# A change to a kernel

A Trainium2 kernel in raw Bass. Each change is traced through the code before it is run; then its result is given, and at the end why.

## The inputs

From the reference program:

~~~python
D_MODEL = 1024
BATCH = 1
SEQ = 512
DEPTH = 4
N_MIXERS = 4
EPS = 1e-6
CONV_WIDTH = 1024
CONV_K = 3
FOX_HEADS = 8
FOX_HEAD_DIM = 128
FOX_WIDTH = FOX_HEADS * FOX_HEAD_DIM
Q_BLOCK = 128
GDN_HEADS = 8
GDN_HEAD_DIM = 128
GDN_WIDTH = GDN_HEADS * GDN_HEAD_DIM
GDN_CONV_K = 4
GDN_CHUNK = 64
SWA_HEADS = 16
SWA_KV_HEADS = 4
SWA_GROUP = SWA_HEADS // SWA_KV_HEADS
SWA_HEAD_DIM = 64
SWA_WIDTH = SWA_HEADS * SWA_HEAD_DIM
SWA_KV_WIDTH = SWA_KV_HEADS * SWA_HEAD_DIM
WINDOW = 128
ROPE_THETA = 10000.0
N_CONV_LAYERS = (DEPTH + 3) // 4
N_FOX_LAYERS = (DEPTH + 2) // 4
N_GDN_LAYERS = (DEPTH + 1) // 4
N_SWA_LAYERS = DEPTH // 4
DEPTH_2 = 1
N_MEM = 256
SB_HEADS = 8
SB_HEAD_DIM = 64
SB_WIDTH = SB_HEADS * SB_HEAD_DIM
ML_HEADS = 4
ML_HEAD_DIM = 128
ML_WIDTH = ML_HEADS * ML_HEAD_DIM
ML_CONV = 4
ML_CHUNK = 128
XA_HEADS = 4
XA_HEAD_DIM = 128
XA_WIDTH = XA_HEADS * XA_HEAD_DIM
N_BRANCH = 3
D_FF = 2816
FF_CONV = 3
IN_TOTAL = sum(IN_SIZES)
_drawn_inputs = setup_inputs
def setup_inputs(seed=0):
    out = dict(first_inputs(seed))
    for name, value in second_inputs(seed + 1).items():
        if name != "x":
            out[name + "_2"] = value
    return out
def setup_inputs(seed=0):
    import zlib
    import numpy as np
    out = dict(_drawn_inputs(seed))
    spreads = {}
    factors = {'swa_sinks': 8.0,
     'g_mix_2': 4.313,
     'ml_conv_b_2': 64.0,
     'ml_b_i_2': 200.0,
     'ml_g_out_2': 34.358,
     'g_mem_2': 8.0,
     'xa_g_q_2': 8.0,
     'xa_g_k_2': 8.0,
     'g_ffn_2': 13.55,
     'ff_conv_b_2': 27.482}
    for name, (base, spread) in spreads.items():
        noise = np.random.default_rng([zlib.crc32(name.encode()), seed]).standard_normal(out[name].shape)
        drawn = base * np.exp(spread * noise) if base else spread * noise
        out[name] = __import__('jax').numpy.asarray(drawn.astype(out[name].dtype))
    for name, factor in factors.items():
        out[name] = (out[name] * factor).astype(out[name].dtype)
    return out
~~~

## The kernel

This version passes the check below. Parts that the changes do not touch are left out, as marked.

~~~python
from contextlib import ExitStack
import numpy as np
import concourse.bass as bass
from concourse import mybir
P = 128
T = 512
D = 1024
NT = T // P
ND = D // P
MEM = 256
FOX_H = GDN_H = 8
ML_H = XA_H = 4
SWA_H, SWA_KV = 16, 4
SB_H = 8
HD = 64
# ... lines 16 to 19 left out
KU = 8
RAW, SPLIT, BANKS = 3, 3, 3
def stream():
    units, tiles = [], {}
    def tile(weight, i, kc, cols, operand, tokens=T, k0=0, tag=None):
        tiles[tag or (weight, i)] = len(tiles)
# ... lines 26 to 28 left out
    def residual(weight):
        for i in range(ND):
            tile(weight, i, ND, P, "y")
    for j in range(ND):
        for part in (1, 2, 0, 3):
# ... lines 34 to 37 left out
        for part in range(4):
# ... lines 39 to 43 left out
        for part in range(4):
# ... lines 45 to 57 left out
        for part in range(4):
            tile("w_ml", part * ML_H + h, ND, P, "xw4")
    for j in range(SB_H // 2):
        for part in range(3):
# ... lines 62 to 81 left out
UNITS, TILES = stream()
LAST_UNIT = {u[9]: n for n, u in enumerate(UNITS)}
# ... lines 84 to 91 left out
NCOL = sum(k for _, k in COL_NAMES)
ROW_NAMES = ["fox_b_f", "gdn_a_log", "gdn_dt_bias", "ml_b_i_2", "ml_b_f_2"]
SM = {"fox": 0, "swa": 32, "xa": 48}
SCORES = {"fox": 0, "swa": 32, "xa": 64}
SCALED = {"fox": 0, "swa": 32, "xa": 40}
VT = {"fox": 0, "swa": 8, "xa": 10, "ml": 12, "sb": 16}
MATS = ["ident", "ones", "mean_d", "mean_h", "upper_incl", "upper", "neg_lower_incl", "neg_ones",
# ... lines 99 to 101 left out
def constants():
# ... lines 103 to 108 left out
    for o in range(P):
        lo = o % HD < half
# ... lines 111 to 128 left out
def block_program(nc, a, out):
    f32, f32r, i32 = mybir.dt.float32, mybir.dt.float32r, mybir.dt.int32
    ALU, ACT, AX = mybir.AluOpType, mybir.ActivationFunctionType, mybir.AxisListType
    mult, add, sub, mx, mn = ALU.mult, ALU.add, ALU.subtract, ALU.max, ALU.min
    with ExitStack() as ctx:
        def sb(name, shape, dt=f32):
            return ctx.enter_context(nc.sbuf_tensor(name, shape, dt))
        sems = {}
        def s(name):
            if name not in sems:
                sems[name] = ctx.enter_context(nc.semaphore(name))
            return sems[name]
# ... lines 141 to 143 left out
        with nc.sbuf_tensor("spare", [P, 8, T], f32) as spare:
            pass
        y8_hi, y8_lo = sb("y8_hi", [P, 4, T], f32r), sb("y8_lo", [P, 4, T], f32r)
        raw = sb("raw", [P, RAW, KU * P])
        w_hi, w_lo = sb("w_hi", [P, SPLIT, KU * P], f32r), sb("w_lo", [P, SPLIT, KU * P], f32r)
        rstd = sb("rstd", [P, T])
        cols, mats = sb("cols", [P, NCOL]), sb("mats", [P, len(MATS), P])
        rows = sb("rows", [8, len(ROW_NAMES)])
# ... lines 152 to 157 stand in the diff
        ps_aux = ctx.enter_context(nc.psum_tensor("ps_aux", [P, T], f32))
        operands = {"y": (y_hi, y_lo), "merged": (xw_hi, xw_lo), "u": (y_hi, y_lo)}
        def carve():
            at = [0]
            def take(*shape):
                n = int(np.prod(shape))
                view = arena[:, at[0]:at[0] + n]
                at[0] += n
                assert at[0] <= ARENA, at[0]
                if len(shape) == 2:
                    view = view.rearrange("p (a b) -> p a b", a=shape[0])
                if len(shape) == 3:
                    view = view.rearrange("p (a b c) -> p a b c", a=shape[0], b=shape[1])
                return view
            return take
# ... lines 173 to 176 left out
        def col(name, i=0, n=P):
            return cols[0:n, COL[name] + i:COL[name] + i + 1]
# ... lines 179 to 185 left out
        SWA_BASE = [0, P, 0, 2 * P]
# ... lines 187 to 189 left out
        rstd_mem = sb("rstd_mem", [P, MEM])
# ... lines 191 to 198 left out
        gdn = dict(q=A(2, T), k=A(2, T), v=A(2, T), z=A(2, T), kb=A(T), qd=A(2, T), DT=A(T), LT=A(T), Tm=A(T), U=A(T),
                   QK=A(T), eG=A(2, T), kd=A(T), beta=A(T), g=A(T), u=A(3 + T), t=A(T), n=A(T),
# ... lines 201 to 207 stand in the diff
        swa["L"].append(sq[:, 1:3, :].rearrange("p a (b c) -> p (a b) c", b=2))
        A = carve()
        mk = A(2 * ND, MEM)
        memx = spare[:, 4:8, :].rearrange("p a (c t) -> p (a c) t", t=MEM)
        kv_end = 2 * ND * MEM
        mem_k, mem_v = mk[:, 0:XA_H, :], mk[:, XA_H:2 * XA_H, :]
        A = carve()
        A(2 * XA_H * MEM)
        ml = dict(q=A(2, T), k=A(2, T), v=A(T), o=A(2, T), u=A(3 + T), t=A(T), m=A(T), nm=A(T), M=A(T), em=A(T),
                  rn=A(T), den=A(T), t2=A(T), ST=A(W4), vt=A(NT, P), gc=A(NT, 4))
        ml.update(g=ml["t2"], ones=ml["rn"], r1=ml["den"])
        A = carve()
        A(2 * XA_H * MEM)
# ... lines 221 to 225 left out
        A(2 * XA_H * MEM)
        xa = dict(q=A(4, T), L=A(NT, MEM), PT=A(2, T), n=A(T), st=A(3, NT))
# ... lines 228 to 231 left out
        A(2 * XA_H * MEM)
        sq2 = A(3, T)
        rstd_final, mix_w = sb("rstd_final", [P, T]), sb("mix_w", [P, ND])
        def tile_of(weight, i):
            return TILES[(weight, i)]
        def bank_read(t):
# ... lines 238 to 243 stand in the diff
        NORM_COL = [("norm_w", 0), ("norm_w", ND), ("norm_w", 2 * ND), ("norm_w", 3 * ND), ("g_mix_2", 0), ("g_ffn_2", 0)]
        X_IN = [("x_in0", 16), ("x_in1", 16), ("x_in2", 32), ("x_in2", 32), ("x_in3", 32), ("x_in3", 32), ("x_in4", 32), ("x_in4", 32)]
        block = ctx.enter_context(nc.Block())
        @block.sync
        def _(sp):
            def weights(n):
                w, i, k0, kc, c = UNITS[n][:5]
                sp.dma_start(raw[:, n % RAW, 0:kc * c], a[w][i][:, k0 * c:(k0 + kc) * c]).then_inc(s(f"w_raw{n % RAW}"), 16)
            for m in range(ND):
                sp.dma_start(x[:, m, :], a["x"][m]).then_inc(s(X_IN[m][0]), 16)
                if m == 0:
                    sp.dma_start(cols[:], a["cols"]).then_inc(s("cols_in"), 16)
                if m in (0, 1, 3):
                    weights((m + 1) // 2)
# ... lines 258 to 261 left out
            for n in range(RAW, len(UNITS)):
                sp.wait_ge(s("w_split"), n - RAW + 1)
                weights(n)
# ... lines 265 to 267 left out
            sp.wait_ge(s("stored"), 16 * ND)
        @block.gpsimd
        def _(pool):
# ... lines 271 to 279 stand in the diff
            def made(name):
                count[name] = count.get(name, 0) + 1
                return count[name]
# ... lines 283 to 285 left out
            def tt(o, p, q, op):
                return dve.tensor_tensor(o, p, q, op)
            def ts(o, p, a1, op0, a2=None, op1=None):
                return dve.tensor_scalar(o, p, a1, a2, op0, op1) if op1 else dve.tensor_scalar(o, p, a1, None, op0)
            def stt(o, p, sc, q, op0, op1):
                return dve.scalar_tensor_tensor(o, p, sc, q, op0, op1)
            lo_done = [0]
# ... lines 293 to 299 stand in the diff
                    subtract(lo_done[0])
            def take(t, ahead=True):
                if ahead:
                    weights(t)
                assert lo_done[0] > LAST_UNIT[t]
                dve.wait_ge(s("unit_done"), LAST_UNIT[t] + 1)
                return ps_lin[:, t % BANKS, :], f"evacuated{t % BANKS}"
            def evac(t, dst, n=P, tokens=T, scale=None, ahead=True):
                ps, freed = take(t, ahead)
                tt(dst, ps[0:n, 0:tokens], (rstd if scale is None else scale)[0:n, 0:tokens], mult).then_inc(s(freed), 1)
                dve.wait_ge(s(freed), reads(t))
            def split(src, hi, lo, ready):
                step(dve.tensor_copy(hi, src))
                tt(lo, src, hi.bitcast(f32), sub).then_inc(s(ready), 1)
                dve.wait_ge(s(ready), made(ready))
            def normed(m, norm):
                name, base = NORM_COL[norm]
                w = mix_w[:, m:m + 1] if norm == 4 else col(name, base + m)
                ts(xw_hi[:, m, :], x[:, m, :], w, mult).then_inc(s("x_ready"), 1)
                dve.wait_ge(s("x_ready"), made("x_ready"))
                stt(xw_lo[:, m, :], x[:, m, :], w, xw_hi[:, m, :].bitcast(f32), mult, sub).then_inc(s("xw_ready"), 1)
                dve.wait_ge(s("xw_ready"), made("xw_ready"))
            def add_square(k, m):
                if k and m:
# ... lines 324 to 334 stand in the diff
                        add_square(norm if norm < 4 else 6, m - 1)
                    if beside:
                        beside(m)
                add_square(norm if norm < 4 else 6, ND - 1)
            def conv_taps(t, u, taps, weight, stride, j, bias=None, signal=None):
# ... lines 340 to 342 left out
                else:
                    step(ts(t, u[:, back:back + T], col(weight, back * stride + j), mult, bias, add))
                for k in range(back):
                    tap = stt(t, u[:, k:k + T], col(weight, k * stride + j), t, mult, add)
# ... lines 347 to 377 left out
            ts(F["r1"][0:8, :], F["r1"][0:8, :], row("fox_b_f", 8), add).then_inc(s("softplus_in"), 1)
            dve.wait_ge(s("softplus_in"), made("softplus_in"))
            dve.wait_ge(s("softplus_out"), 1)
            step(stt(F["r1"][0:8, :], F["r1"][0:8, :], 0.0, F["ab"][0:8, :], mn, sub))
            dve.tensor_tensor_scan(F["c"][0:8, :], F["ones"][0:8, :], F["r1"][0:8, :], 0.0, mult, add).then_inc(s("fox_c"), 1)
            dve.wait_ge(s("fox_c"), made("fox_c"))
            for r in range(FOX_H + 1):
                h = r - 1
                if r < FOX_H:
                    evac(tile_of("fox_w_in", r), F["q"][:, r % 2, :])
                if r == FOX_H:
                    weights(tile_of("fox_w_out", 0))
                if h >= 0:
                    st = F["st"]
                    dve.wait_ge(s("fox_cb"), h + 1)
                    for i in range(NT):
                        n = (i + 1) * P
                        dve.wait_ge(s("sm_scores"), NT * h + i + 1)
                        stt(F["L"][:, i, 0:n], ps_att[:, i, 0:n], FOX_HD ** -0.5, F["cb"][:, 0:n], mult, sub).then_inc(s("fox_scored"), 1)
                        dve.wait_ge(s("fox_scored"), made("fox_scored"))
                        step(tt(blk(F["L"][:, i, :], i), blk(F["L"][:, i, :], i), mat("causal_add"), add))
# ... lines 399 to 401 left out
                if r < FOX_H:
                    evac(tile_of("fox_w_in", 8 + r), F["k"][:, r % 2, :])
                if h >= 0:
                    for i in range(NT):
                        n = (i + 1) * P
                        dve.wait_ge(s("sm_exp"), NT * h + i + 1)
                        step(dve.reciprocal(st[:, 2, i:i + 1], st[:, 1, i:i + 1]))
                        ts(F["L"][:, i, 0:n], F["L"][:, i, 0:n], st[:, 2, i:i + 1], mult).then_inc(s("sm_p"), 1)
# ... lines 410 to 415 stand in the diff
                        dve.tensor_copy(F["PT"][:, j, j * P:], ps_att[:, j, j * P:]).then_inc(s("fox_pt_dve"), 1)
                        dve.wait_ge(s("fox_pt_dve"), made("fox_pt_dve"))
                if r < FOX_H:
                    evac(tile_of("fox_w_in", 24 + r), F["z"][:, r % 2, :])
                if h >= 0:
                    dve.wait_ge(s("sm_out"), h + 1)
                    dve.wait_ge(s("z_silu"), h + 9)
# ... lines 423 to 429 stand in the diff
            step(dve.memset(F["u"][:, 0:3], 0.0))
            step(dve.memset(F["ones"][R8, :], 1.0))
            evac(tile_of("gdn_w_beta", 0), F["r1"][R8, :], n=8)
            dve.wait_ge(s("gdn_tanh"), 1)
            step(ts(F["beta"][R8, :], F["r1"][R8, :], 0.5, mult, 0.5, add))
            evac(tile_of("gdn_w_a", 0), F["r2"][R8, :], n=8)
            ts(F["r2"][R8, :], F["r2"][R8, :], row("gdn_dt_bias", 8), add).then_inc(s("softplus_in"), 1)
            dve.wait_ge(s("softplus_in"), made("softplus_in"))
            dve.wait_ge(s("softplus_out"), 2)
            step(stt(F["r2"][R8, :], F["r2"][R8, :], 0.0, F["r3"][R8, :], mx, add))
            step(ts(F["r2"][R8, :], F["r2"][R8, :], F["ea"][R8, :], mult, -1.0, mult))
            for c in range(NT):
                dve.tensor_tensor_scan(blk(F["g"][R8, :], c), blk(F["ones"][R8, :], c), blk(F["r2"][R8, :], c), 0.0, mult, add).then_inc(s("gdn_cumsum"), 1)
# ... lines 443 to 448 left out
            dve.tensor_copy(F["cols"].rearrange("p a b c -> p (a b c)"), ps_aux[:, 0:4 * NT * 8]).then_inc(s("columns"), 1)
            dve.wait_ge(s("columns"), made("columns"))
            def gdn_tile(r, part):
                t = tile_of("gdn_w_in", part * 8 + r)
                dst = F["qkvz"[part]][:, r % 2, :]
                if part == 3:
                    evac(t, dst, ahead=False)
                    yield
                    weights(t)
# ... lines 458 to 484 left out
            def column(i, h):
                return F["cols"][:, i, :, h:h + 1].to_broadcast([P, NT, P])
            def gdn_decay(h):
                dve.wait_ge(s("gdn_bcG"), h + 1)
                for c in range(NT):
                    stt(blk(F["DT"], c), blk(ps_att[:, 2, :], c), F["cols"][:, 3, c, h:h + 1], mat("before"), add, mn).then_inc(s("gdn_diff"), 1)
                dve.wait_ge(s("gdn_diff"), NT * (h + 1))
            def gdn_head(h, fill):
# ... lines 493 to 504 left out
                if h == GDN_H - 1:
                    weights(tile_of("gdn_w_out", 0))
# ... lines 507 to 515 left out
                U0 = chunks(F["Uc"])
                for top in (0, HD):
                    step(tt(U0[top:top + HD], chunks(F["LT"])[top:top + HD, :, top:top + HD], over_chunks(mat("pairs0_ident")[top:top + HD, 0:HD], HD), mult))
# ... lines 519 to 524 stand in the diff
                    d = 1 << l
                    part = lambda ap: ap[:, 0:NT * HD].rearrange("p (b two d) -> p b two d", two=2, d=d)[:, :, 0, :]
                    dve.wait_ge(s("gdn_XT"), 6 * h + l)
# ... lines 528 to 535 left out
                    if l < 6:
                        dve.wait_ge(s("gdn_TX"), 5 * h + l)
                        tt(part(F["Tm"]), part(F["Tm"]), ps_att[:, 1, 0:P].rearrange("p (b d) -> p b d", d=d), add).then_inc(s("gdn_T"), 1)
                        dve.wait_ge(s("gdn_T"), 5 * h + l)
# ... lines 540 to 543 left out
                for c in range(NT):
# ... lines 545 to 547 left out
                    if c < NT - 1:
                        dve.wait_ge(s("gdn_S"), (NT - 1) * h + c + 1)
                        if c == 0:
                            dve.tensor_copy(F["S"], ps_aux[:, 0:P]).then_inc(s("gdn_state"), 1)
                        else:
                            stt(F["S"], F["S"], F["eG"][:, h % 2, (c + 1) * P - 1:(c + 1) * P], ps_aux[:, 0:P], mult, add).then_inc(s("gdn_state"), 1)
# ... lines 554 to 566 left out
            for r in range(GDN_H + 1):
# ... lines 568 to 582 left out
                for _ in pieces:
                    pass
            gdn_out_scale(GDN_H - 1)
            split(v_tmp[:], y_hi[:, GDN_H - 1, :], y_lo[:, GDN_H - 1, :], "y_ready")
            memv = [z[:].rearrange("p a (c t) -> p (a c) t", t=MEM) for z in (y8_hi, y8_lo)]
            def mem_normed(m):
                if m == 0:
                    dve.wait_ge(s("mem_sq"), 4)
                    for n in (4, 2, 1):
                        tt(mem_sq[:, 0:n * MEM], mem_sq[:, 0:n * MEM], mem_sq[:, n * MEM:2 * n * MEM], add).then_inc(s("mem_added"), 1)
                        dve.wait_ge(s("mem_added"), made("mem_added"))
                step(ts(memv[0][:, m, :], memx[:, m, :], col("g_mem_2", m), mult))
                stt(memv[1][:, m, :], memx[:, m, :], col("g_mem_2", m), memv[0][:, m, :].bitcast(f32), mult, sub).then_inc(s("mem_ready"), 1)
            def swa_angles():
                F = swa
                pos, ang, kk, rr = F["q"], F["qr"], F["s2"], F["sin"]
# ... lines 599 to 602 left out
                step(ts(kk, ang, 1.0 / TWO_PI[0], mult, MAGIC, add))
                step(ts(kk, kk, -MAGIC, add))
                for part in TWO_PI[1:]:
                    yield
                    step(stt(ang, kk, -part, ang, mult, add))
                yield
                ts(rr, ang, PI_F, mn, -PI_F, mx).then_inc(s("swa_angle"), 1)
                dve.wait_ge(s("swa_angle"), made("swa_angle"))
            angles = swa_angles()
            def beside(m):
# ... lines 613 to 619 stand in the diff
            for L in F["L"]:
                step(dve.memset(L[:, 0, 0:P], 0.0))
            dve.wait_ge(s("rstd_ready"), 4)
            dve.wait_ge(s("swa_sin"), 2)
            for kt in range(2):
                evac(tile_of("swa_w_in", 8 + kt), F["q"], )
                for g in range(2):
# ... lines 627 to 629 left out
                    tt(F["k"][:, 2 * kt + g, :], F["k"][:, 2 * kt + g, :], F["qr"], add).then_inc(s("swa_k"), 1)
                    dve.wait_ge(s("swa_k"), made("swa_k"))
            for vt in range(2):
                if vt:
                    dve.wait_ge(s("v_turned"), VT["swa"] + vt)
# ... lines 635 to 637 left out
            dve.wait_ge(s("v_turned"), VT["swa"] + 2)
            def swa_query(j):
                ps, _ = take(tile_of("swa_w_in", j))
                tt(F["q"], ps, F["cos"], mult).then_inc(s("swa_qcos"), 1)
                dve.wait_ge(s("swa_qcos"), j + 1)
            def swa_rope(j):
                dve.wait_ge(s("swa_qrot"), j + 1)
                step(tt(F["s2"], ps_aux[:], F["sin"], mult))
                tt(F["q"], F["q"], F["s2"], add).then_inc(s("swa_q"), 1)
                dve.wait_ge(s("swa_q"), made("swa_q"))
            def swa_masked(j, half):
                n, L, st = 2 * j + half, F["L"][2 * half + j % 2], F["st"][:, 4 * half:4 * half + 4, :]
                masks = mats[:, MAT["window_add"]:MAT["window_add"] + 2, :].rearrange("p a b -> p (a b)")
                if j > 1:
                    dve.wait_ge(s("sm_turned"), SCORES["swa"] + 4 * (j - 1))
                dve.wait_ge(s("sm_scores"), SCORES["swa"] + 4 * j + half + 1)
                stt(L[:, 0, P:], ps_att[:, 2 * half, 0:P], HD ** -0.5, mat("causal_add"), mult, add)
                stt(L[:, 1, :], ps_att[:, 2 * half, P:3 * P], HD ** -0.5, masks, mult, add)
                dve.wait_ge(s("sm_scores"), SCORES["swa"] + 4 * j + 2 + half + 1)
                step(stt(L[:, 2:4, :], ps_att[:, 2 * half + 1, :].rearrange("p (a b) -> p a b", a=2), HD ** -0.5,
                         masks.unsqueeze(1).to_broadcast([P, 2, 2 * P]), mult, add))
# ... lines 659 to 662 left out
            def swa_sums(j, half):
                st = F["st"][:, 4 * half:4 * half + 4, :]
                dve.wait_ge(s("sm_exp"), SM["swa"] + 2 * j + half + 1)
                step(tt(st[:, 1, :], st[:, 1, :], st[:, 2, :], add))
# ... lines 667 to 672 left out
            def swa_out(j):
                dve.wait_ge(s("sm_out"), 8 + j + 1)
# ... lines 675 to 677 left out
                split(v_tmp[:], y_hi[:, j, :], y_lo[:, j, :], "y_ready")
            swa_query(0)
# ... lines 680 to 685 stand in the diff
                    swa_out(j - 2)
                if j < ND - 1:
                    swa_query(j + 1)
                swa_sums(j, 0)
                swa_sums(j, 1)
# ... lines 691 to 697 stand in the diff
            def add_both(m):
                for i, acc in enumerate((sq[:, 0:3, :], sq2)):
                    if m:
# ... lines 701 to 710 stand in the diff
            add_both(ND - 1)
            dve.wait_ge(s("rstd_mem"), 1)
            def memory(i):
                evac(tile_of("w_mem_kv_2", i), (mem_k if i < XA_H else mem_v)[:, i % XA_H, :], tokens=MEM, scale=rstd_mem)
            for i in range(BANKS):
# ... lines 716 to 719 left out
            for i in range(BANKS, 5):
# ... lines 721 to 726 left out
            R4 = slice(0, 4)
# ... lines 728 to 730 left out
            step(ts(F["g"][R4, :], F["g"][R4, :], row("ml_b_i_2", 4), add))
            evac(tile_of("ml_w_f", 0), F["r1"][R4, :], n=ML_H)
            ts(F["r1"][R4, :], F["r1"][R4, :], row("ml_b_f_2", 4), add).then_inc(s("softplus_in"), 1)
            dve.wait_ge(s("softplus_in"), made("softplus_in"))
            dve.wait_ge(s("softplus_out"), 3)
            step(stt(F["r1"][R4, :], F["r1"][R4, :], 0.0, F["em"][R4, :], mn, sub))
            step(dve.tensor_tensor_scan(F["m"][R4, :], F["ones"][R4, :], F["r1"][R4, :], 0.0, mult, add))
            step(tt(F["g"][R4, :], F["g"][R4, :], F["m"][R4, :], sub))
            step(dve.tensor_tensor_scan(F["M"][R4, :], F["g"][R4, :], F["g"][R4, :], 0.0, mx, mx))
            step(ts(F["nm"][R4, :], F["M"][R4, :], -1.0, mult))
            tt(F["m"][R4, :], F["nm"][R4, :], F["m"][R4, :], sub).then_inc(s("rows_ready"), 1)
# ... lines 742 to 746 left out
            for g in range(2):
# ... lines 748 to 750 left out
                dve.wait_ge(s("v_turned"), VT["xa"] + g + 1)
                dve.tensor_copy(mem_v[:, 2 * g:2 * g + 2, :].rearrange("p a b -> p (a b)"), ps_att[:, 2 + g, :]).then_inc(s("xa_v"), 1)
            dve.wait_ge(s("xa_k"), 2)
            for r in range(ML_H + 1):
                h = r - 1
                for part in range(4):
                    if h >= 0:
                        hh, rn, den = F["t2"], F["rn"], F["den"]
                        if part == 0:
                            dve.wait_ge(s("ml_M"), h + 1)
                            for j in range(NT):
                                ts(F["ST"][:, OFF[j]:OFF[j] + T - j * P], F["M"][:, j * P:], F["gc"][:, j, h:h + 1], add, 0.0, mn).then_inc(s("ml_diff"), 1)
# ... lines 763 to 782 left out
                    if r < ML_H:
# ... lines 784 to 790 left out
                        elif part == 2:
                            if r:
                                dve.wait_ge(s("v_turned"), VT["ml"] + r)
# ... lines 794 to 806 left out
            def sb_log_weights(n):
                for b in range(NT):
                    d = F["L"][n % 2][:, OFF[b]:OFF[b] + T - b * P]
                    dve.wait_ge(s("sb_after"), NT * n + b + 1)
                    tt(d, d, ps_att[:, b, b * P:], add).then_inc(s("sb_logw"), 1)
# ... lines 812 to 828 left out
            for n in range(SB_H):
# ... lines 830 to 833 left out
                if even:
                    if j:
                        sb_out(j - 1)
                    dve.wait_ge(s("v_turned"), VT["sb"] + j + 1)
                    src = ps_aux[:].rearrange("p (b c) -> p b c", b=NT)
                    for half in range(2):
                        d = slice(half * HD, (half + 1) * HD)
                        dve.tensor_copy(F["vp"][:, half, :, d], src[:, :, d]).then_inc(s("sb_v"), 1)
# ... lines 842 to 859 left out
            def gate_out(n):
                b, m = n // ND, n % ND
                dve.wait_ge(s("gate_tanh"), n + 1)
                ps, freed = take(tile_of(BRANCHES[b], m))
                dst = mg["m"][:, m, :] if b == 0 else mg["t"]
                stt(dst, mg["sg"][:, n % 2, :], 1.0, ps, add, mult).then_inc(s(freed), 1)
                dve.wait_ge(s(freed), reads(tile_of(BRANCHES[b], m)))
# ... lines 867 to 873 left out
            for h in range(XA_H):
                st = F["st"]
                for g in range(2):
                    dve.wait_ge(s("sm_scores"), SCORES["xa"] + 2 * h + g + 1)
# ... lines 878 to 886 left out
                tt(F["L"], F["L"], st[:, 2, :].unsqueeze(2).to_broadcast([P, NT, MEM]), mult).then_inc(s("sm_p"), 1)
                dve.wait_ge(s("sm_p"), made("sm_p"))
                gate_out(2 * h)
                for b in range(2):
                    dve.wait_ge(s("sm_turned"), SCORES["xa"] + 2 * h + b + 1)
# ... lines 892 to 895 left out
                dve.wait_ge(s("sm_out"), 16 + h + 1)
# ... lines 897 to 911 left out
            def down(g):
                for m in range(ND):
                    ps, freed = take(TILES[("down", g, m)])
                    tt(x[:, m, :], x[:, m, :], ps, add).then_inc(s(freed), 1)
                    dve.wait_ge(s(freed), reads(TILES[("down", g, m)]))
# ... lines 917 to 928 left out
        def _(act):
# ... lines 930 to 966 left out
            def norm(tiles=None):
                k = norm_no[0]
                for m in range(ND):
                    if tiles:
                        act.wait_ge(bank_read(tiles[m]), reads(tiles[m]))
# ... lines 972 to 994 left out
            for r in range(FOX_H + 1):
                h = r - 1
                st = F["st"]
                if h >= 0:
# ... lines 999 to 1006 left out
                    act.wait_ge(s("v_turned"), h + 1)
# ... lines 1008 to 1019 left out
            norm([tile_of("fox_w_out", m) for m in range(ND)])
# ... lines 1021 to 1131 left out
            act.dma_start(swa["q"].bitcast(i32), a["positions"]).then_inc(s("pos_in"), 16)
            act.wait_ge(s("mem_in"), 16)
            for m in range(4):
                act.activation(mem_sq[:, m * T:(m + 1) * T], memx[:, 2 * m:2 * m + 2, :].rearrange("p a b -> p (a b)"), ACT.Square).then_inc(s("mem_sq"), 1)
            norm([tile_of("gdn_w_out", m) for m in range(ND)])
# ... lines 1137 to 1142 left out
            for vt in range(2):
                act.wait_ge(s("v_turned"), VT["swa"] + vt + 1)
                activation(F["v"][:, vt, :], ps_aux[:], ACT.Copy).then_inc(s("swa_v"), 1)
            def swa_raw(j):
                t = tile_of("swa_w_in", j)
                act.wait_ge(s("swa_qcos"), j + 1)
                activation(F["qr"], ps_lin[:, t % BANKS, :], ACT.Copy).then_inc(bank_read(t), 1)
# ... lines 1150 to 1153 left out
            def swa_turned(j):
                if j:
                    act.wait_ge(s("sm_out"), 8 + j)
                for half in range(2):
                    for pairs in range(2):
                        act.wait_ge(s("sm_turned"), SCORES["swa"] + 2 * (2 * j + half) + pairs + 1)
# ... lines 1160 to 1163 left out
            for j in range(ND):
                use(ACT.Exp)
                for half in range(2):
                    n, L, st = 2 * j + half, F["L"][2 * half + j % 2], F["st"][:, 4 * half:4 * half + 4, :]
                    act.wait_ge(s("sm_max"), SM["swa"] + n + 1)
# ... lines 1169 to 1187 left out
                t = tile_of("swa_w_out", m)
# ... lines 1189 to 1218 left out
            for r in range(ML_H + 1):
                h = r - 1
                for part in range(4):
                    if h >= 0:
# ... lines 1223 to 1234 left out
                        if part == 1:
                            act.wait_ge(s("v_turned"), VT["ml"] + h + 1)
# ... lines 1237 to 1295 left out
            for h in range(XA_H):
# ... lines 1297 to 1300 left out
                for i in range(NT):
                    last = activation(F["L"][:, i, :], ps_att[:, i // 2, (i % 2) * MEM:(i % 2 + 1) * MEM], ACT.Exp, scale=XA_HD ** -0.5, bias=st[:, 0, i:i + 1], accum_out=st[:, 1, i:i + 1])
# ... lines 1303 to 1307 left out
            norm([tile_of("w_o_2", m) for m in range(ND)])
# ... lines 1309 to 1313 left out
        def _(pe):
            waited = {}
            def need(name, n):
                if n > waited.get(name, 0):
                    pe.wait_ge(s(name), n)
                    waited[name] = n
            at = [0, 0]
            y_layer = {"conv_w_out": 0, "fox_w_out": 1, "gdn_w_out": 2, "swa_w_out": 3}
            def project(chunks):
# ... lines 1323 to 1329 stand in the diff
                            need(f"evacuated{bank}", reads(t - BANKS))
                    if operand.startswith("xw"):
                        need("xw_ready", ND * int(operand[2:]) + kk + 1)
                        hi, lo = xw_hi[:, kk, :], xw_lo[:, kk, :]
                    elif operand == "mem":
                        need("mem_ready", kk + 1)
                        hi, lo = (z[:, (kk % 2) * MEM:(kk % 2 + 1) * MEM] for z in y_at(8 + kk // 2))
                    else:
                        base = {"w_ml_out_2": 4, "w_xa_out_2": 8}.get(operand, 0)
                        ready = {"w_sb_out_2": ("sb_y", kk + 1), "w_ml_out_2": ("ml_y", kk + 1), "w_xa_out_2": ("xa_y", kk + 1),
# ... lines 1340 to 1346 stand in the diff
                    ins = pe.matmul(o, wl, hi, start=False, stop=last and k == kc - 1)
                    if k == kc - 1:
                        ins.then_inc(s("unit_done"), 1)
                    at[:] = (n, k + 1) if k < kc - 1 else (n + 1, 0)
            def three_one(k, j):
                n = at[0] + j
                weight, i, _, kc, c, operand, tokens, first, last, t = UNITS[n]
                if k == 0:
                    need("w_split", n + 1)
                    need(f"evacuated{t % BANKS}", reads(t - BANKS))
                need("y_ready", ND * y_layer[weight] + k + 1)
                wh, wl = w_hi[:, n % SPLIT, k * c:(k + 1) * c], w_lo[:, n % SPLIT, k * c:(k + 1) * c]
                o = ps_lin[0:c, t % BANKS, 0:tokens]
                pe.matmul(o, wh, y_hi[:, k, :], start=k == 0, stop=False)
                pe.matmul(o, wh, y_lo[:, k, :], start=False, stop=False)
                ins = pe.matmul(o, wl, y_hi[:, k, :], start=False, stop=k == kc - 1)
                if k == kc - 1:
                    ins.then_inc(s("unit_done"), 1)
            def three(k0, k1):
                for k in range(k0, k1):
                    for j in range(BANKS):
                        three_one(k, j)
                if k1 == ND:
                    at[:] = (at[0] + BANKS, 0)
# ... lines 1371 to 1394 left out
            def first_tile(t, k):
                need("w_split", t + 1)
                need("xw_ready", k + 1)
                wh, wl = w_hi[:, t, k * P:(k + 1) * P], w_lo[:, t, k * P:(k + 1) * P]
# ... lines 1399 to 1419 left out
            for r in range(FOX_H + 1):
# ... lines 1421 to 1424 left out
                if h >= 0:
# ... lines 1426 to 1432 left out
                    for i in range(NT):
                        mm(ps_att[:, i, 0:(i + 1) * P], blk(F["q"][:, b, :], i), F["k"][:, b, 0:(i + 1) * P]).then_inc(s("sm_scores"), 1)
# ... lines 1435 to 1438 left out
                if h >= 0:
                    pe.wait_ge(bank_read(tile_of("fox_w_in", 16 + h)), reads(tile_of("fox_w_in", 16 + h)))
                    pe.wait_ge(*aux("v_out", h + 1))
                    for i in range(NT):
                        last = tr(blk(ps_aux, i), blk(F["v"][:, b, :], i))
                        if i == NT - 1:
                            last.then_inc(s("v_turned"), 1)
# ... lines 1446 to 1461 left out
                if h >= 0:
                    pe.wait_ge(*aux("head_out", h + 1))
                    for j in range(NT):
                        pe.wait_ge(s("fox_pt_act" if j % 2 else "fox_pt_dve"), 2 * h + j // 2 + 1)
                        last = mm(ps_aux[:, j * P:], F["vt"][:, j, :], F["PT"][:, j, j * P:], j == 0, j == NT - 1)
                        if j == NT - 1:
                            last.then_inc(s("sm_out"), 1)
# ... lines 1469 to 1497 left out
            def gdn_head(h, fill):
# ... lines 1499 to 1532 left out
                for l in range(1, 7):
                    d = 1 << l
                    n = HD // 2 if l < 5 else HD
                    tiles = [(c, slice(b, b + n), b, b % HD) for c in range(NT) for b in range(0, P, n)]
# ... lines 1537 to 1540 left out
                    else:
                        pe.wait_ge(s("gdn_T"), 5 * h + l - 1)
# ... lines 1543 to 1617 left out
            mm(ps_aux[:, 0:MEM], mat("mean_d"), mem_sq[:, 0:MEM]).then_inc(s("mem_ss"), 1)
# ... lines 1619 to 1622 left out
            for kt in range(2):
                t = tile_of("swa_w_in", 8 + kt)
                pe.wait_ge(bank_read(t), reads(t))
                pe.wait_ge(s("gdn_o"), GDN_H)
                pe.wait_ge(s("gdn_nw"), GDN_H)
# ... lines 1628 to 1632 left out
            for vt in range(2):
                pe.wait_ge(bank_read(tile_of("swa_w_in", 10 + vt)), reads(tile_of("swa_w_in", 10 + vt)))
                pe.wait_ge(*aux("swa_v", vt + 1))
                for i in range(NT):
                    last = tr(blk(ps_aux, i), blk(F["q"], i))
                    if i == NT - 1:
                        last.then_inc(s("v_turned"), 1)
# ... lines 1640 to 1644 left out
            def swa_scores(j):
# ... lines 1646 to 1650 left out
                for i in range(NT):
                    lo = max(0, i - 1)
                    for half in range(2):
                        d = slice(half * HD, (half + 1) * HD)
                        last = mm(ps_att[:, 2 * half + i // 2, SWA_BASE[i]:SWA_BASE[i] + (i + 1 - lo) * P],
                                  blk(F["q"][d, :], i), F["k"][d, j // 2, lo * P:(i + 1) * P])
                        if i % 2:
                            last.then_inc(s("sm_scores"), 1)
            def swa_turn(j, more):
                pe.wait_ge(s("sm_max"), SM["swa"] + min(2 * j + 4, 2 * ND))
                for half in range(2):
                    if half:
                        pe.wait_ge(s("swa_p1"), j + 1)
                    else:
                        pe.wait_ge(s("sm_p"), SCALED["swa"] + j + 1)
                    for i in range(NT):
                        ps, base = ps_att[:, 2 * half + i // 2, :], SWA_BASE[i]
                        for part in range(0 if i else 1, 2):
                            last = tr(ps[:, base:base + P], F["L"][2 * half + j % 2][:, i, part * P:(part + 1) * P])
# ... lines 1670 to 1672 left out
            def swa_pv(j):
# ... lines 1674 to 1683 left out
                last.then_inc(s("sm_out"), 1)
            swa_rotate(0)
            for j in range(ND):
# ... lines 1687 to 1705 stand in the diff
            pe.wait_ge(*aux("rstd_ready", 5))
            pe.wait_ge(s("sq_added"), 5 * (ND - 1))
            pe.wait_ge(s("swa_pt"), 4 * ND)
# ... lines 1709 to 1725 left out
            for i in range(2 * XA_H):
                last = tr(blk(ps_att[:, 2 + i // 4, :], i % 4), blk(mem_v[:, i // 2, :], i % 2))
                if i % 4 == 3:
                    last.then_inc(s("v_turned"), 1)
            for r in range(ML_H + 1):
                h = r - 1
                b = h % 2
                for part in range(4):
                    if h >= 0:
# ... lines 1735 to 1747 left out
                        if part == 1:
                            pe.wait_ge(bank_read(tile_of("w_ml", 2 * ML_H + h)), reads(tile_of("w_ml", 2 * ML_H + h)))
                            pe.wait_ge(*aux("v_out", FOX_H + h + 1))
                            for j in range(NT):
                                last = tr(blk(ps_aux, j), blk(F["v"], j))
                                if j == NT - 1:
                                    last.then_inc(s("v_turned"), 1)
                        if part == 2:
                            pe.wait_ge(s("v_out"), FOX_H + h + 1)
# ... lines 1757 to 1800 left out
            for n in range(SB_H):
# ... lines 1802 to 1806 left out
                if even:
# ... lines 1808 to 1813 left out
                    last.then_inc(s("v_turned"), 1)
# ... lines 1815 to 1826 left out
            for h in range(XA_H):
                pe.wait_ge(s("xa_q"), h + 1)
                for i in range(NT):
                    last = mm(ps_att[:, i // 2, (i % 2) * MEM:(i % 2 + 1) * MEM], blk(F["q"][:, h, :], i), mem_k[:, h, :])
                    if i % 2:
                        last.then_inc(s("sm_scores"), 1)
# ... lines 1833 to 1846 left out
                last.then_inc(s("sm_out"), 1)
# ... lines 1848 to 1855 left out
def weight_tiles(w, cols=P):
# ... lines 1857 to 1888 left out
~~~

## The check

Each version is built for the chip and then run in the instruction-level simulator with its race detector on. The run must end, and the outputs must be finite and agree with the reference within bounds. A version can fail by a data race, a semaphore race, a deadlock, NaN or inf, wrong values, a read of memory that it has not written, or a refusal by the build. The simulator fills memory that was never written with NaN and refuses most reads of bytes that still belong to an earlier tile.

## Change 1, to the kernel above

~~~diff
--- before.py
+++ after.py
@@ -152,6 +152,8 @@
         freq, sinks = sb("freq", [P, 1]), sb("sinks", [P, SWA_H])
         v_tmp, sq = sb("v_tmp", [P, T]), sb("sq", [P, 3, T])
         ARENA = 12560
+        with nc.sbuf_tensor("aside", [P, 8 * T], f32r) as aside:
+            pass
         arena = sb("arena", [P, ARENA])
         ps_lin = ctx.enter_context(nc.psum_tensor("ps_lin", [P, BANKS, T], f32))
         ps_att = ctx.enter_context(nc.psum_tensor("ps_att", [P, 4, T], f32))
@@ -201,7 +203,7 @@
                    S=A(P), cols=A(4, NT, 8), ea=A(1))
         gdn.update(be=gdn["kb"], el=gdn["qd"][:, 0, :], r1=gdn["DT"], r2=gdn["LT"], r3=gdn["kd"], ones=gdn["QK"],
                    nwT=gdn["LT"], vn=gdn["Tm"], X=[None] + [spare[:, i, :] for i in range(6)], Uc=spare[:, 0, NT * HD:], kbg=spare[:, 6, :], vb=spare[:, 7, :])
-        mem_sq = arena[:, 0:ND * MEM]
+        mem_sq = arena[:, 14 * T:14 * T + ND * MEM]
         A = carve()
         swa = dict(k=A(4, T), v=A(2, T), cos=A(T), sin=A(T), q=A(T), qr=A(T), z=A(3, T), L=[A(NT, 2 * P) for _ in range(3)],
                    PT=A(2, 2 * NT - 1, P), st=A(8, NT), s2=v_tmp[:])
@@ -238,6 +240,24 @@
             return s(f"evacuated{t % BANKS}")
         def reads(t):
             return t // BANKS + 1
+        ASIDE = {LAST_UNIT[tile_of(w, 3)]: w for w in ("fox_w_out", "gdn_w_out", "swa_w_out")}
+        def w_whole(n, cols):
+            if n not in ASIDE:
+                return w_hi[:, n % SPLIT, 0:cols], w_lo[:, n % SPLIT, 0:cols]
+            if ASIDE[n] == "swa_w_out":
+                lo = aside[:, T * 2:T * 6].rearrange("p (a b c) -> p a b c", a=2, b=2)[:, :, 0, :]
+                return aside[:, 0:2 * T].rearrange("p (a c) -> p a c", a=2), lo
+            free = aside[:, 0:8 * T].rearrange("p (a b c) -> p a b c", a=4, b=2)[:, :, 0, :]
+            return free[:, 0:2, :], free[:, 2:4, :]
+        def w_piece(n, k, c):
+            hi, lo = w_whole(n, KU * P)
+            if n in ASIDE:
+                part = slice(k % 4 * P, k % 4 * P + P)
+                return hi[:, k // 4, part], lo[:, k // 4, part]
+            return hi[:, k * c:(k + 1) * c], lo[:, k * c:(k + 1) * c]
+        def w_raw(n, cols):
+            src = raw[:, n % RAW, 0:cols]
+            return src.rearrange("p (a c) -> p a c", a=2) if n in ASIDE else src
         GDN_FILL = {"tok": 4, "squares": 4, "A": 5, "U0": 3}
         LAST_FILL = sum(GDN_FILL.values())
         BRANCHES = ("w_sb_out_2", "w_ml_out_2", "w_xa_out_2")
@@ -271,9 +291,15 @@
             pool.memset(v_tmp[:, 0:P], 1.0 / D).then_inc(s("mean_set"), 1)
             for n, (w, i, k0, kc, c, _, _, _, _, t) in enumerate(UNITS):
                 pool.wait_ge(s(f"w_raw{n % RAW}"), 16 * (n // RAW + 1))
-                if n >= SPLIT:
+                if ASIDE.get(n) == "fox_w_out":
+                    pool.wait_ge(s("sm_scores"), NT * (FOX_H - 1))
+                elif ASIDE.get(n) == "gdn_w_out":
+                    pool.wait_ge(s("gdn_T"), 5 * (GDN_H - 2) + 4)
+                elif ASIDE.get(n) == "swa_w_out":
+                    pool.wait_ge(s("sm_scores"), SCORES["swa"] + 4 * (ND - 2))
+                elif n >= SPLIT:
                     pool.wait_ge(s("unit_done"), n - SPLIT + 1)
-                pool.tensor_scalar(w_hi[:, n % SPLIT, 0:kc * c], raw[:, n % RAW, 0:kc * c], 1.0, 0.0, mult, add).then_inc(s("w_rounded"), 1)
+                pool.tensor_scalar(w_whole(n, kc * c)[0], w_raw(n, kc * c), 1.0, 0.0, mult, add).then_inc(s("w_rounded"), 1)
         @block.vector
         def _(dve):
             count = {}
@@ -293,7 +319,13 @@
             def subtract(n):
                 kc, c = UNITS[n][3], UNITS[n][4]
                 dve.wait_ge(s("w_rounded"), n + 1)
-                tt(w_lo[:, n % SPLIT, 0:kc * c], raw[:, n % RAW, 0:kc * c], w_hi[:, n % SPLIT, 0:kc * c].bitcast(f32), sub).then_inc(s("w_split"), 1)
+                if ASIDE.get(n) == "fox_w_out":
+                    dve.wait_ge(s("v_turned"), FOX_H - 1)
+                elif ASIDE.get(n) == "swa_w_out":
+                    dve.wait_ge(s("sm_scores"), SCORES["swa"] + 4 * (ND - 2))
+                    dve.wait_ge(s("sm_out"), FOX_H + 4)
+                hi, lo = w_whole(n, kc * c)
+                tt(lo, w_raw(n, kc * c), hi.bitcast(f32), sub).then_inc(s("w_split"), 1)
                 lo_done[0] = n + 1
             def weights(t):
                 while lo_done[0] < min(LAST_UNIT[t] + SPLIT, len(UNITS)):
@@ -324,11 +356,18 @@
                     dve.wait_ge(s("sq_ready"), ND * k + m + 1)
                     tt(sq[:, 0, :], sq[:, 0, :], sq[:, 1 + m % 2, :], add).then_inc(s("sq_added"), 1)
                     dve.wait_ge(s("sq_added"), made("sq_added"))
-            def residual(tiles, norm, beside=None):
-                for m in range(ND):
-                    ps, freed = take(tiles[m])
+            def residual(tiles, norm, beside=None, together=0):
+                def added(m):
+                    ps, freed = take(tiles[m], m >= together)
                     tt(x[:, m, :], x[:, m, :], ps, add).then_inc(s(freed), 1)
                     dve.wait_ge(s(freed), reads(tiles[m]))
+                for m in range(together):
+                    added(m)
+                for m in range(ND):
+                    if m >= together:
+                        added(m)
+                    elif m != 1:
+                        weights(tiles[2 if m == 0 else 3])
                     if norm is not None:
                         normed(m, norm)
                     if m and norm is not None:
@@ -410,6 +449,8 @@
                         dve.wait_ge(s("sm_p"), made("sm_p"))
                 if r < FOX_H:
                     evac(tile_of("fox_w_in", 16 + r), F["v"][:, r % 2, :])
+                if r == FOX_H:
+                    weights(tile_of("fox_w_out", 1))
                 if h >= 0:
                     for j in range(0, NT, 2):
                         dve.wait_ge(s("sm_turned"), NT * h + j + 1)
@@ -423,7 +464,7 @@
                     tt(v_tmp[:], ps_aux[:], F["z"][:, h % 2, :], mult).then_inc(s("head_out"), 1)
                     dve.wait_ge(s("head_out"), made("head_out"))
                     split(v_tmp[:], y_hi[:, h, :], y_lo[:, h, :], "y_ready")
-            residual([tile_of("fox_w_out", m) for m in range(ND)], 2)
+            residual([tile_of("fox_w_out", m) for m in range(ND)], 2, together=BANKS)
             dve.wait_ge(s("rstd_ready"), 3)
             F = gdn
             R8 = slice(0, 8)
@@ -519,6 +560,8 @@
                 tt(U0, U0, over_chunks(mat("pairs0_ident")[:, HD:]), add).then_inc(s("gdn_U0"), 1)
                 dve.wait_ge(s("gdn_A"), 2 * h + 2)
                 tt(F["QK"], ps_att[:, 1, :], F["DT"], mult).then_inc(s("gdn_QK"), 1)
+                if h == GDN_H - 1:
+                    weights(tile_of("gdn_w_out", 1))
                 fill(GDN_FILL["U0"])
                 fill(1)
                 for l in range(1, 7):
@@ -613,7 +656,7 @@
                 mem_normed(m)
                 if m:
                     next(angles, None)
-            residual([tile_of("gdn_w_out", m) for m in range(ND)], 3, beside)
+            residual([tile_of("gdn_w_out", m) for m in range(ND)], 3, beside, BANKS)
             for _ in angles:
                 pass
             F = swa
@@ -680,6 +723,8 @@
             swa_rope(0)
             evac(tile_of("swa_w_in", 12), F["z"][:, 0, :])
             for j in range(ND):
+                if j == ND - 1:
+                    weights(tile_of("swa_w_out", 0))
                 for half in range(2):
                     swa_masked(j, half)
                 if j > 1:
@@ -691,7 +736,7 @@
                 if j < ND - 1:
                     swa_rope(j + 1)
                     evac(tile_of("swa_w_in", 13 + j), F["z"][:, (j + 1) % 3, :])
-            weights(tile_of("swa_w_out", 0))
+            weights(tile_of("swa_w_out", 1))
             swa_out(ND - 2)
             swa_out(ND - 1)
             step(tt(mix_w[:], cols[:, COL["final_norm_w"]:COL["final_norm_w"] + ND], cols[:, COL["g_mix_2"]:COL["g_mix_2"] + ND], mult))
@@ -701,10 +746,17 @@
                         dve.wait_ge(s("sq_ready"), 4 * ND + 2 * m + i + 1)
                         tt(acc[:, 0, :], acc[:, 0, :], acc[:, 1 + m % 2, :], add).then_inc(s("sq_added"), 1)
                         dve.wait_ge(s("sq_added"), made("sq_added"))
-            for m in range(ND):
-                ps, freed = take(tile_of("swa_w_out", m))
+            def swa_added(m):
+                ps, freed = take(tile_of("swa_w_out", m), m >= BANKS)
                 tt(x[:, m, :], x[:, m, :], ps, add).then_inc(s(freed), 1)
                 dve.wait_ge(s(freed), reads(tile_of("swa_w_out", m)))
+            for m in range(BANKS):
+                swa_added(m)
+            for m in range(ND):
+                if m >= BANKS:
+                    swa_added(m)
+                elif m != 1:
+                    weights(tile_of("swa_w_out", 2 if m == 0 else 3))
                 normed(m, 4)
                 if m:
                     add_both(m - 1)
@@ -1323,7 +1375,7 @@
                 for _ in range(chunks):
                     n, k = at
                     weight, i, k0, kc, c, operand, tokens, first, last, t = UNITS[n]
-                    slot, bank, kk = n % SPLIT, t % BANKS, k0 + k
+                    bank, kk = t % BANKS, k0 + k
                     if k == 0:
                         need("w_split", n + 1)
                         if first and t >= BANKS:
@@ -1340,7 +1392,7 @@
                                  "merged": ("merged", kk + 1), "u": ("u_ready", kk + 1)}.get(operand)
                         need(*(ready or ("y_ready", ND * y_layer[weight] + kk + 1)))
                         hi, lo = y_at((base + kk) % 12)
-                    wh, wl = w_hi[:, slot, k * c:(k + 1) * c], w_lo[:, slot, k * c:(k + 1) * c]
+                    wh, wl = w_piece(n, k, c)
                     o = ps_lin[0:c, bank, 0:tokens]
                     pe.matmul(o, wh, hi, start=first and k == 0, stop=False)
                     pe.matmul(o, wh, lo, start=False, stop=False)
@@ -1687,19 +1739,22 @@
                 swa_scores(j)
                 if j < ND - 1:
                     tile()
+                else:
+                    three(0, 3)
                 if j:
                     swa_turn(j - 1, True)
                 if j < ND - 1:
                     project(ND // 2)
                     swa_rotate(j + 1)
                     project(ND // 2)
+                else:
+                    three(3, 4)
                 if j:
                     swa_pv(j - 1)
-            three(0, 5)
+            three(4, 6)
             swa_turn(ND - 1, False)
-            three(5, 6)
+            three(6, 7)
             swa_pv(ND - 1)
-            three(6, 7)
             three(7, ND)
             tile(ND - BANKS)
             tile(2)
~~~

### Trace

1. The diff, hunk by hunk.
 - `aside`: a [P, 8T] f32r tensor, opened and closed just before `arena`, so it is meant to share the first 4096 columns of `arena`.
 - `mem_sq` moves from columns 0..2048 to 7168..9216.
 - `ASIDE`, `w_whole`, `w_piece`, `w_raw`: tile 3 of `fox_w_out`, `gdn_w_out` and `swa_w_out` gets split weights in `aside` instead of `w_hi`/`w_lo`.
 - Pool: new waits on `sm_scores` and `gdn_T` replace `unit_done` for those three units.
 - `subtract`: waits on `v_turned`, `sm_scores`, `sm_out`.
 - `residual`: `together`, which adds tiles 0..2 before norming.
 - Fox, gdn: an earlier `weights(...,1)` and `together=BANKS`.
 - Swa: `weights(swa_w_out, 0)` at j=7, `weights(...,1)` after the loop, `swa_added`.
 - PE: `w_piece` in `project`; the `three` calls are redistributed.

2. Space and shapes. `aside` is 4096·4 = 16384 bytes, closed before `arena` (50240 bytes) opens, the same form as `spare` over `y8_hi`/`y8_lo`. No net growth. `w_whole` gives [P, 2, 512] and `w_raw` for kc·c = 1024 gives the same shape. `w_piece` for k=0, 3, 4, 7 gives `(0, 0:128)`, `(0, 384:512)`, `(1, 0:128)`, `(1, 384:512)`: all 1024 columns in order. Pool reads and writes SBUF only, which is legal, and `hi.bitcast(f32)` keeps a 4-byte element. Closed.

3. Do slots collide afterwards? Call tile 3's unit n. Unit n+1 (tile 4) uses slot (n-2)%3 after `unit_done` n-1, so tile 1 is finished. Unit n+3 uses slot n%3, last held by tile 0's unit n-3. `raw` is still recycled through `w_split`, which counts every unit in order. `three_one` touches only tiles 0..2, which are not in `ASIDE`. Closed.

4. Does `together` starve the splits? `take(tiles[m], False)` for m=0..2 needs those units split, which the earlier `weights(...,0)` did. Then m=0 calls `weights(tiles[2])`, units of tiles 3 and 4; m=2 calls `weights(tiles[3])`, tile 5, whose Pool wait is tile 2 done. Tile 3's bank is freed by `added(0)`. No cycle.

5. Fox. If q, k, v, z come first in its arena (the carve line is left out), `free` covers slot 0 of each. Pool's wait `NT * (FOX_H - 1)` = 28 puts the scores of heads 0..6 behind it, so q0 and k0 are free. `v_turned` >= 7 frees v0. z0 of head 6 is read by DVE at the end of r=7, before the subtract in r=8. The printed lines show no fault.

6. Gdn. T = 512, so `free` is 0..512, 1024..1536, 2048..2560, 3072..3584: q0, k0, v0, z0. Head 7 uses slot 1. Pool waits `gdn_T` >= 5·6+4 = 34, level 4 of head 6. Whether `kd` or `gdn_out_scale(6)` still reads k0 or z0 later is in lines left out; that stays open.

7. What else writes those columns while tile 3 of `gdn_w_out` is live? Swa places k at 0..2048, v at 2048..3072, cos at 3072..3584, sin at 3584..4096. DVE writes `rr = F["sin"]`, outside the tile. The printed ACT writes into v come after `norm([...])`, whose loop waits for all eight tiles' evacuations. DVE's `F["k"]` writes follow `residual`. No conflict in printed lines.

8. The new `mem_sq` at 14T..18T covers gdn's U, QK and eG (14T, 15T, 16T..18T). ACT's ordering behind the last readers of these columns sits in lines left out. Afterwards, PE reads `mem_sq[:, 0:MEM]` at 14T..14T+256, which is swa's `L[0][:, 2, :]`. DVE writes that only after swa's `sm_scores`, from later matmuls, and the Trainium skill's TensorE page says matmuls complete in program order. Closed on that side.

9. Swa's recycling. hi is columns 0..1024 = k[0], k[1]; lo is `aside[:, 1024:3072]` with the first half of each pair, so 1024..1536 = k[2] and 2048..2560 = v[0]. `sm_scores` >= 32+24 = 56 means queries j=0..5 are done; j=6, 7 read k[3]. `sm_out` >= 12 means `swa_pv` 0..3 are done, the users of v[0]. The old contents are free.

10. PE order at j=7: `three(0, 3)` needs `y_ready` up to 27, from `swa_out(2)`, done in iteration 4. `weights(swa_w_out, 0)` comes before `swa_masked(7, ...)` and needs only the last input unit done, which `evac` of tile 19 already met. `three(4, 6)` needs `swa_out(5)`, whose `sm_out` 14 came from iteration 6. `three(6, 7)` before `swa_pv(7)` needs `swa_out(6)`, whose `sm_out` 15 comes from `swa_pv(6)`. The tile 3 subtract ahead of it waits, beside `w_rounded`, only for 56 and 12. No deadlock.

11. Who writes 0..1536 and 2048..2560 while PE still needs swa tile 3? `mem_k`/`mem_v` start only after `add_both(ND - 1)`. The other candidate is `A(2 * XA_H * MEM)` followed by `sq2 = A(3, T)`. The skip is 2·4·256 = 2048 columns, and every printed use of that skip follows a fresh `carve()`. Hence `sq2[:, 0, :]` is 2048..2560, exactly the lo half for k = 4..7 of tile 3. The lines directly before it are left out; a longer offset would be the only escape.

12. When is `sq2[:, 0, :]` written? `add_both` sums `acc[:, 0, :] + acc[:, 1 + m % 2, :]` for m ≥ 1, so row 0 receives the m=0 square, signalled through `sq_ready`. ACT's loop has `t = tile_of("swa_w_out", m)`; its body is left out, but that square depends on `x[:, 0, :]`, made by `swa_added(0)`. Before the change those columns were v[0], dead by then, so nothing beyond tile 0's evacuation was needed.

13. When does PE read them? Tile 3 is projected after `three(7, ND)`, once `need(f"evacuated{bank}", reads(t - BANKS))` is met, by the very increment of `swa_added(0)` that releases ACT. PE runs 24 matmuls, k = 4..7 reading `lo[:, 1, part]` at 2048..2560, while ACT writes a square into the same bytes. The architecture page of the Trainium skill says the engines run in parallel and meet only at semaphores. No printed wait makes ACT wait for tile 3's `unit_done`. DVE's sum for m=1 would further rewrite the row without waiting for tile 3 either.

14. Weighing. The splitting, the slots and the `three` order close. Steps 5, 6 and 8 leave unseen readers in fox and gdn, also race-type risks. The strongest fault is step 13: `sq2` was not moved, while `mem_sq` was, and ACT's m=0 square is unordered against PE's reads of tile 3's low weights. The race detector should report this before values are compared. The forecast is a data race, with the left-out carve lines before `sq2` as the main doubt.

Verdict before the run: it fails with a data race (chance of passing: 27 in 100).

### Result

The version failed with a data race.

~~~text
RaceCondition: Single-core race (core 0)
WRITE(arena) without proper synchronization with prior op READ(aside) which is PE instruction #6235, but this WRITE is only synchronized with PE instructions through #6214.
Prior Instruction I-16082 :  PE Matmult out=[dt.float32@ps_lin_set+1024:[[1536, 128], [1, 512]]] in=[dt.float32r@y_hi_set+2048:[[4096, 128], [1, 512]], dt.float32r@aside_set+2048:[[4096, 128], [1, 128]]] start_tensor_calc=False stop_tensor_calc=False tile_size=(128, 128) tile_position=(0, 0) 
Current Instruction I-8217 : ACT Activation out=[dt.float32@arena_set+2048:[[12560, 128], [1, 512]]] in=[dt.float32@x_set:[[4096, 128], [1, 512]], 0, dt.float32@cols_set+32:[[407, 128], [1, 1]], 0] func=ActivationFunctionType.Square  update:S[sq_ready]++1
~~~

## Trying a fix

Steps 11 to 13 found it: ACT I-8217 squares `x[:, 0, :]` into `arena` 2048, `sq2[:, 0, :]`, while PE I-16082 reads `aside` 2048, the low weights of `swa_w_out` tile 3 at k = 4. `sq2` has to leave 2048..2560.

~~~diff
--- before.py
+++ after.py
@@ -233,4 +233,5 @@
         A = carve()
         A(2 * XA_H * MEM)
+        A(T)
         sq2 = A(3, T)
         rstd_final, mix_w = sb("rstd_final", [P, T]), sb("mix_w", [P, ND])
~~~

`sq2` now covers 2560..4096, clear of tile 3's ranges 0..1536 and 2048..2560. It takes over v[1], cos and sin, whose printed readers, `swa_pv` and `swa_rope`, end before `swa_added(0)`. The space stays far below `ARENA`. The row with the sum now lies on `ml` q[1] instead of q[0]; an early writer there, or a later fault that the first hid, is the remaining risk. A pass is likely. Chance of passing: 85 in 100.

The patched version passed the check.

The run confirms that moving `sq2` to 2560..4096 clears the race; it was not made on a chip. The patch cures the fault, adds no wait and keeps the parking of tile 3. "`sq2` has to leave 2048..2560" is too strong: making the first Square wait for tile 3's last matmul would also have ordered the two accesses. "whose printed readers, `swa_pv` and `swa_rope`" is false: `swa_query` reads `F["cos"]`, and the body of `swa_pv` is left out, so that part was a guess.

## Why change 1 failed

The rule that decides is on the Trainium skill's architecture page: engines run in parallel and meet only through semaphores, so a chip is open to the same hazard. Before the change, all projection weights stood in `w_hi` and `w_lo`. By step 9 the last user of v[0] was `swa_pv(3)`, whose body is left out; every `swa_pv` precedes `three(7, ND)`. Waiting for tile 0's sum therefore sufficed for the Square.

The trace in hindsight. Steps 11 to 13 decided it, with the right columns, writer and reader. Step 11 goes beyond the print in "every printed use of that skip follows a fresh `carve()`": the kernel prints four uses, and a printed `carve()` directly precedes two (the context of the patch shows a third, before `sq2`); in the trace the offset of `sq2` rested on left-out lines, and the message's `arena_set+2048` settles it. Step 4 is false in "units of tiles 3 and 4": `weights(...,1)` had already split tile 3, so `weights(tiles[2])` adds only tile 4. Step 13's second hazard, the DVE sum into the same row, is gone in the patched version. The doubts of steps 5, 6 and 8 rested on left-out lines; the patched version keeps those accesses, which the simulator accepts; a chip was not run.

To carry over. When weights are parked in recycled arena columns, list every later view carved over those columns, and check that each write through such a view is ordered, directly or through other waits, after the last matmul that reads the parked weights there. Where it is not, add the order or keep the view and the weights on different columns.
